# A change to a kernel

A Trainium2 kernel in raw Bass. Each change is traced through the code before it is run; then its result is given, and at the end why.

## The inputs

From the reference program:

~~~python
D_MODEL = 1024
BATCH = 1
SEQ = 512
DEPTH = 2
GRID_W = 64
CTX_LEN = 256
GDN_DK = 128
GDN_DV = 128
GDN_W = D_MODEL // 2
GDN_HEADS = GDN_W // GDN_DV
FNET_W = D_MODEL // 4
FNET_GROUPS = 4
FNET_GDIM = FNET_W // FNET_GROUPS
CONV_W = D_MODEL // 4
CONV_GROUPS = 4
MIX_W = GDN_W + FNET_W + CONV_W
SHORT_CONV = 3
CONV_K = 31
CHUNK = 64
QKV_OFF = 0
Z_OFF = 3 * GDN_W
A_OFF = Z_OFF + GDN_W
B_OFF = A_OFF + 2 * GDN_HEADS
F_OFF = B_OFF + 2 * GDN_HEADS
C_OFF = F_OFF + FNET_W
IN_W = C_OFF + 2 * CONV_W
PEER_HEADS = 8
PEER_NKEYS = 128
PEER_EXPERTS = PEER_NKEYS * PEER_NKEYS
PEER_TOPK = 16
PEER_DQ = 256
PEER_DH = PEER_DQ // 2
PEER_BLOCK = 128
EPS = 1e-6
NEG = -1e30
kernel_name = "hybrid_gdn_fnet_conformer_peer_dit"
_drawn_inputs = setup_inputs
def setup_inputs(seed: int = 0) -> dict:
    key = jax.random.key(seed)
    ks = jax.random.split(key, 24)
    D = D_MODEL
    nrm = lambda k, shape, s: jax.random.normal(k, shape, jnp.float32) * s
    dt = jnp.exp(jax.random.uniform(ks[11], (DEPTH, 2, GDN_HEADS), jnp.float32,
                                    math.log(1e-3), math.log(1e-1)))
    return {
        "x": nrm(ks[0], (BATCH, SEQ, D), 1.0),
        "c": nrm(ks[1], (BATCH, D), 1.0),
        "ctx": nrm(ks[2], (BATCH, CTX_LEN, D), 1.0),
        "c_ctx": nrm(ks[3], (D,), 1.0),
        "w_mod": nrm(ks[4], (DEPTH, D, 6 * D), 0.5 * D ** -0.5),
        "b_mod": nrm(ks[5], (DEPTH, 6 * D), 0.01),
        "norm1": 1.0 + nrm(ks[6], (DEPTH, D), 0.02),
        "norm2": 1.0 + nrm(ks[7], (DEPTH, D), 0.02),
        "w_in": nrm(ks[8], (DEPTH, D, IN_W), D ** -0.5),
        "conv_qkv": nrm(ks[9], (DEPTH, SHORT_CONV, 3 * GDN_W), SHORT_CONV ** -0.5),
        "a_log": jnp.log(jax.random.uniform(ks[10], (DEPTH, 2, GDN_HEADS), jnp.float32, 1.0, 16.0)),
        "dt_bias": dt + jnp.log(-jnp.expm1(-dt)),
        "gdn_norm": 1.0 + nrm(ks[12], (DEPTH, GDN_DV), 0.02),
        "dw_w": nrm(ks[13], (DEPTH, CONV_K, CONV_W), CONV_K ** -0.5),
        "dw_b": nrm(ks[14], (DEPTH, CONV_W), 0.02),
        "gn_w": 1.0 + nrm(ks[15], (DEPTH, CONV_W), 0.02),
        "gn_b": nrm(ks[16], (DEPTH, CONV_W), 0.02),
        "w_out": nrm(ks[17], (DEPTH, MIX_W, D), MIX_W ** -0.5),
        "peer_wq": nrm(ks[18], (DEPTH, D, PEER_HEADS * PEER_DQ), D ** -0.5),
        "peer_keys": nrm(ks[19], (DEPTH, PEER_HEADS, 2, PEER_NKEYS, PEER_DH), PEER_DH ** -0.5),
        "peer_u": nrm(ks[20], (DEPTH, PEER_EXPERTS, D), D ** -0.5),
        "peer_v": nrm(ks[21], (DEPTH, PEER_EXPERTS, D), 1.0),
        "final_norm": 1.0 + nrm(ks[22], (D,), 0.02),
    }
def setup_inputs(seed=0):
    import zlib
    import numpy as np
    out = dict(_drawn_inputs(seed))
    spreads = {}
    factors = {'c_ctx': 2.688,
     'gdn_norm': 3.255,
     'dw_b': 2.849,
     'gn_w': 3.179,
     'gn_b': 3.343,
     'final_norm': 2.821}
    for name, (base, spread) in spreads.items():
        noise = np.random.default_rng([zlib.crc32(name.encode()), seed]).standard_normal(out[name].shape)
        drawn = base * np.exp(spread * noise) if base else spread * noise
        out[name] = __import__('jax').numpy.asarray(drawn.astype(out[name].dtype))
    for name, factor in factors.items():
        out[name] = (out[name] * factor).astype(out[name].dtype)
    return out
~~~

## The kernel

This version passes the check below. Parts that the changes do not touch are left out, as marked.

~~~python
import concourse.bass as bass
from concourse import mybir
from contextlib import ExitStack, contextmanager
FP32 = mybir.dt.float32
U32 = mybir.dt.uint32
ALU = mybir.AluOpType
ACT = mybir.ActivationFunctionType
AXX = mybir.AxisListType.X
P = 128
D = 1024
KD = D // P
SEQ, CTX = 512, 256
T = SEQ + CTX
NT = T // P
NC = CTX // P
DEPTH = 2
# ... lines 17 to 27 left out
PH, NKEYS, TOPK = 8, 128, 16
HP = 2 * PH
SLOTS = PH * TOPK
EPS = 1e-6
# ... lines 32 to 61 left out
def phase(nc, kit, *names, gathers=0):
    with ExitStack() as st:
        kit.phases += 1
        sems = [st.enter_context(nc.semaphore(f"{n}_{kit.phases}")) for n in names]
        yield sems
        for numbers in runs([s.num for s in sems[:gathers]]):
            nc.gpsimd.dma_reset(numbers)
            nc.gpsimd.sem_clear(numbers)
        for numbers in runs([s.num for s in sems[gathers:]]):
            nc.sync.sem_clear(numbers)
        nc.all_engine_barrier()
def linker(eng, sem):
    count = [0]
    def link(ins):
        count[0] += 1
        ins.then_inc(sem, 1)
        eng.wait_ge(sem, count[0])
    return link
# ... lines 80 to 107 left out
            def _(sp):
                sp.dma_start(kit.condT[:], kit.cond_t).then_inc(cond_in, 16)
                for k in range(KD):
                    sp.dma_start(piece(k), mod_weights(kit, 0, 0, k)).then_inc(w_in[k], 16)
                for j in range(MOD_GROUPS):
                    for s in range(2):
                        sp.dma_start(row[32 * j + s:32 * j + s + 1, :], mod_bias(kit, 0, 0, j)).then_inc(bias_in, 16)
                sp.dma_start(kit.cst[:], kit.consts).then_inc(const_in, 16)
                sp.dma_start(kit.prms[:], kit.prm_t).then_inc(prm_in, 16)
                sp.wait_ge(row_ready, MOD_GROUPS)
                for j in range(MOD_GROUPS):
                    sp.dma_start(mod_store(kit, 0, 0, j), row[32 * j:32 * j + 2, :]).then_inc(stored, 16)
                sp.wait_ge(const_in, 16)
                sp.wait_ge(prm_in, 16)
                sp.wait_ge(stored, 16 * MOD_GROUPS)
            @block.scalar
            def _(act):
                act.wait_ge(cond_in, 16)
                nc.scalar.activation(kit.condT[:], kit.condT[:], ACT.Silu).then_inc(cond_ready, 1)
            @block.tensor
            def _(pe):
                pe.wait_ge(cond_ready, 1)
                for k in range(KD):
                    pe.wait_ge(w_in[k], 16)
                    mod_products(nc, kit, 0, piece(k), k).then_inc(prod_ready, 1)
            @block.vector
            def _(dve):
                nc.vector.memset(kit.eps[:, 0:1], EPS)
                nc.vector.memset(kit.eps[:, 1:2], EPS * P)
                dve.wait_ge(bias_in, 32 * MOD_GROUPS)
                dve.wait_ge(prod_ready, KD)
                for j in range(MOD_GROUPS):
                    part = row[32 * j:32 * j + 2, :]
                    nc.vector.tensor_tensor(part, part, kit.ps[32 * j:32 * j + 2, 0, :], ALU.add
                                            ).then_inc(row_ready, 1)
def norm_in(nc, kit, L, hT, qkvT):
    with ExitStack() as mem, phase(nc, kit, "rows_in", "x_in", "scale_ready", "ss_ready", "ms_ready",
# ... lines 145 to 148 left out
        sb = lambda n, s: mem.enter_context(nc.sbuf_tensor(f"n1{n}_{L}", s, FP32))
        piece = lambda k: kit.arena[:, k % MOD_RING * MOD_COLS:(k % MOD_RING + 1) * MOD_COLS]
        row = kit.arena[:, MOD_RING * MOD_COLS:MOD_RING * MOD_COLS + MOD_N]
        sc = sb("sc", [P, 2, D])
# ... lines 153 to 156 left out
        gain, sq = spare[:, NT * D:(NT + 1) * D], spare[:, (NT + 1) * D:(NT + 2) * D]
        ss = sb("ss", [P, 3, NT])
# ... lines 159 to 186 left out
            def _(act):
                act.wait_ge(x_in, 32)
                for t in range(NT):
                    if t:
                        act.wait_ge(ss_ready, t)
                    nc.scalar.activation(sq[:], xb[:, t, :], ACT.Square, accum_out=ss[:, 0, t:t + 1]
                                         ).then_inc(ss_ready, 1)
                act.wait_ge(ms_ready, 1)
                nc.scalar.activation(ss[:, 2, :], ss[:, 1, :], ACT.Sqrt).then_inc(root_ready, 1)
                for t in range(NT):
                    act.wait_ge(turned, t + 1)
                    b = 2 * (t % 2)
                    nc.scalar.activation(hT[:, :, t * P:(t + 1) * P],
                                         ps[:, b:b + 2, :].rearrange("p b (k n) -> p (b k) n", n=P),
                                         ACT.Copy).then_inc(hT_ready, 1)
# ... lines 202 to 230 left out
            def _(pe):
                def add_piece(k):
                    pe.wait_ge(w_in[k], 16)
                    mod_products(nc, kit, 4, piece(k), k).then_inc(mod_prod, 1)
                for t in range(NT):
                    pe.wait_ge(h_ready, t + 1)
                    if t >= 2:
                        pe.wait_ge(hT_ready, t - 1)
                    for k in range(KD):
                        last = nc.tensor.transpose(ps[:, 2 * (t % 2) + k // 4, (k % 4) * P:(k % 4 + 1) * P],
                                                   hb[:, t % 2, k * P:(k + 1) * P], ident)
                    last.then_inc(turned, 1)
                    if L == 0:
                        add_piece(t)
                for k in range(NT, KD if L == 0 else 0):
                    add_piece(k)
def projection(nc, kit, L, first, hT, qkvT, zs, ab, fT, acc):
# ... lines 248 to 254 left out
    RING = 3
    NF = len(chunks)
    NU = 2 * H
    with ExitStack() as mem, phase(nc, kit, "w0", "w1", "w2", "wz_in", "proj_ready", "proj_read", "p_ready",
# ... lines 259 to 263 left out
        sb = lambda n, s: mem.enter_context(nc.sbuf_tensor(f"pj{n}_{L}", s, FP32))
# ... lines 265 to 269 left out
        sq = kit.arena[:, at:at + 2 * T].rearrange("p (c n) -> p c n", c=2)
# ... lines 271 to 285 left out
            def _(sp):
                for c, off in enumerate(chunks):
                    if c >= RING:
                        sp.wait_ge(proj_ready, c - RING + 1)
                    sp.dma_start(w[:, c % RING, :, :], w_d[:, :, off:off + P]).then_inc(w_in[c % RING], 16)
                    if c == RING:
                        sp.dma_start(wz, w_d[:, :, Z_OFF:F_OFF]).then_inc(wz_in, 16)
# ... lines 293 to 448 left out
            def _(pool):
                if first:
                    nc.gpsimd.memset(qkvT[:, 0:H, 0:CTX], 0.0).then_inc(blank, 1)
                nc.gpsimd.memset(lat[:], 0.0).then_inc(padded, 1)
                nc.gpsimd.memset(ctx[:], 0.0).then_inc(padded, 1)
                nc.gpsimd.memset(pick, 0.0).then_inc(padded, 1)
                nc.gpsimd.memset(row_eps[0:NU, :], EPS).then_inc(padded, 1)
                pool.wait_ge(padded, 4)
                nc.gpsimd.memset(pick[:, 0, NU - 1:NU], float(P)).then_inc(padded, 1)
                nc.gpsimd.memset(pick[:, 1, NU - 1:NU], 1.0).then_inc(padded, 1)
                nc.gpsimd.memset(row_eps[0:H, :], EPS * P).then_inc(padded, 1)
def branches(nc, kit, L, first, fT, acc, mixT, ab, gate):
    G = 2 * H
    RING = 5
# ... lines 463 to 465 left out
    with ExitStack() as mem, phase(nc, kit, "rows_in", "e_alog", "arg_ready", "exp_ready", "dft_in", "mean_ready",
# ... lines 467 to 473 left out
        sb = lambda n, s: mem.enter_context(nc.sbuf_tensor(f"cf{n}_{L}", s, FP32))
        sq = sb("sq", [P, 2, T])
# ... lines 476 to 486 left out
        with nc.Block() as block:
# ... lines 488 to 512 left out
            def _(dve):
# ... lines 514 to 548 left out
                if L == 0:
                    dve.wait_ge(mod_bias_in, 32 * MOD_GROUPS)
                    dve.wait_ge(mod_prod, KD)
                    for j in range(MOD_GROUPS):
                        part = row[32 * j:32 * j + 2, :]
                        nc.vector.tensor_tensor(part, part, ps[32 * j:32 * j + 2, 4, :], ALU.add
                                                ).then_inc(mod_rows, 1)
            @block.scalar
            def _(act):
                act.wait_ge(rows_in, 32)
                nc.scalar.activation(alog[:], alog[:], ACT.Exp).then_inc(e_alog, 1)
                for c in range(2):
                    act.wait_ge(cent_ready, c + 1)
                    nc.scalar.activation(sq[:, c, every], acc[:, c, every], ACT.Square).then_inc(sq_ready, 1)
# ... lines 563 to 572 left out
                for c in range(2):
# ... lines 574 to 577 left out
                    last.then_inc(root_ready, 1)
# ... lines 579 to 648 left out
        sb = lambda n, s: mem.enter_context(nc.sbuf_tensor(f"gd{n}_{L}", s, FP32))
# ... lines 650 to 845 left out
                    link(nc.vector.tensor_tensor(qkd[:, t], qkd[:, t], mask("L"), ALU.mult))
# ... lines 847 to 884 left out
                        last = nc.gpsimd.tensor_tensor(rb, mask("L"), g, ALU.mult)
# ... lines 886 to 942 left out
        sb = lambda n, s: mem.enter_context(nc.sbuf_tensor(f"sc{n}_{L}", s, FP32))
# ... lines 944 to 1016 left out
            def _(act):
                for s in range(NCH):
                    if s >= 2:
                        act.wait_ge(s_ready, s - 1)
                    for d in range(2):
                        t, half, R = place(s, d)
                        for h in range(H):
                            last = nc.scalar.activation(tail[R, s % 2, h, :], kt[R, t, h, :], ACT.Copy,
                                                        scale=decs[R, s, 1, h:h + 1])
                    last.then_inc(tail_ready, 1)
            @block.gpsimd
            def _(pool):
                done = 0
                pool.wait_ge(zeroed, 1)
                for s in range(NCH + 1):
                    if s < NCH:
                        if s:
                            pool.wait_ge(state_ready, s)
                        if done:
                            pool.wait_ge(whole2, done)
                        nc.gpsimd.tensor_tensor(Sd[:], S[:], dts[:, s][:, :, :, None].to_broadcast([P, 2, H, P]),
                                                ALU.mult).then_inc(decayed, 1)
                    for c in ready_at.get(s - 1, [])[1:2]:
                        pool.wait_ge(decayed, min(s + 1, NCH))
                        pool.wait_ge(o_ready, s - S0)
                        whole_output(nc.gpsimd, c).then_inc(whole2, 1)
                        done += 1
def gdn_out(nc, kit, L, first, o, zs, mixT, w_out, w_arrived):
    with ExitStack() as mem, phase(nc, kit, "gain_in", "ms_ready", "root_ready", "y_ready", "turned", "copied",
                                   "dve_step") as (
            gain_in, ms_ready, root_ready, y_ready, turned, copied, dve_step):
        sb = lambda n, s: mem.enter_context(nc.sbuf_tensor(f"go{n}_{L}", s, FP32))
        gain = sb("gain", [P, P])
        sq = sb("sq", [P, (NT - first) * H, P])
        ss = sb("ss", [P, 2, (NT - first) * H])
        ps = kit.ps
        y = o[:, first:].rearrange("p t h n -> p (t h) n")
        N = (NT - first) * H
        with nc.Block() as block:
            @block.sync
            def _(sp):
                sp.dma_start(gain[:], kit.gdn_norm[L:L + 1, :].broadcast_to([P, P])).then_inc(gain_in, 16)
                sp.dma_start(w_out[:], kit.w_out[L].rearrange("(k p) n -> p k n", p=P)).then_inc(w_arrived, 16)
            @block.vector
            def _(dve):
                link = linker(dve, dve_step)
                link(nc.vector.tensor_tensor(sq[:], y, y, ALU.mult))
                link(nc.vector.tensor_reduce(ss[:, 0, :], sq[:], AXX, ALU.add))
                nc.vector.tensor_scalar(ss[:, 1, :], ss[:, 0, :], 1.0 / P, EPS, ALU.mult, ALU.add
                                        ).then_inc(ms_ready, 1)
                dve.wait_ge(gain_in, 16)
                link(nc.vector.tensor_tensor(y, y, gain[:, None, :].to_broadcast([P, N, P]), ALU.mult))
                link(nc.vector.tensor_tensor(y, y, zs[:, first:].rearrange("p t (h n) -> p (t h) n", h=H), ALU.mult))
                dve.wait_ge(root_ready, 1)
                link(nc.vector.reciprocal(ss[:, 1, :], ss[:, 0, :]))
                nc.vector.tensor_tensor(y, y, ss[:, 1, :][:, :, None].to_broadcast([P, N, P]), ALU.mult
                                        ).then_inc(y_ready, 1)
            @block.scalar
            def _(act):
                act.wait_ge(ms_ready, 1)
                nc.scalar.activation(ss[:, 0, :], ss[:, 1, :], ACT.Sqrt).then_inc(root_ready, 1)
                for t in range(first, NT):
                    act.wait_ge(turned, t - first + 1)
                    nc.scalar.activation(mixT[:, 0:H, t * P:(t + 1) * P],
                                         ps[:, t % 4, :].rearrange("p (h n) -> p h n", h=H), ACT.Copy
                                         ).then_inc(copied, 1)
            @block.tensor
            def _(pe):
                pe.wait_ge(y_ready, 1)
                for t in range(first, NT):
                    if t - first >= 4:
                        pe.wait_ge(copied, t - first - 3)
                    for h in range(H):
                        last = nc.tensor.transpose(ps[:, t % 4, h * P:(h + 1) * P], o[:, t, h, :], kit.c("ident"))
                    last.then_inc(turned, 1)
SCORE_SEMS = ["ss_ready", "ms_ready", "root_ready", "h_ready", "h_turned", "hT_ready", "q_ready", "q_copied", "s_ready",
              "s_copied", "picked", "top_ready", "soft_ready", "num_ready", "eid_ready"]
class Scoring:
    def __init__(self, nc, kit, L, before, sems, dve_step, bufs):
        self.nc, self.kit, self.L, self.before = nc, kit, L, before
        (self.ss_ready, self.ms_ready, self.root_ready, self.h_ready, self.h_turned, self.hT_ready, self.q_ready,
         self.q_copied, self.s_ready, self.s_copied, self.picked, self.top_ready, self.soft_ready, self.num_ready,
         self.eid_ready) = sems
        self.link = linker(nc.vector, dve_step)
        self.ss, self.hT, self.q_sb, self.s_sb, self.keysT = (bufs[n] for n in ("ss", "hT", "q", "s", "keysT"))
# ... lines 1102 to 1104 left out
        self.gain, self.rest = self.eq[:, 0:D], self.eq[:, D:D + TOPK * TOPK]
# ... lines 1106 to 1109 left out
    def square(self, j, x):
        self.nc.scalar.activation(self.kit.hc[:, j % 2, :], x, ACT.Square, accum_out=self.ss[:, 0:1]
                                  ).then_inc(self.ss_ready, 1)
    def root(self, j):
        self.nc.scalar.wait_ge(self.ms_ready, j - self.before + 1)
        self.nc.scalar.activation(self.ss[:, 2:3], self.ss[:, 1:2], ACT.Sqrt).then_inc(self.root_ready, 1)
# ... lines 1116 to 1157 left out
    def norm(self, j):
        self.nc.vector.wait_ge(self.ss_ready, j - self.before + 1)
        self.nc.vector.tensor_scalar(self.ss[:, 1:2], self.ss[:, 0:1], 1.0 / D, EPS, ALU.mult, ALU.add
                                     ).then_inc(self.ms_ready, 1)
    def modulate(self, j, x, mod_in, rows):
        nc, link = self.nc, self.link
        nc.vector.wait_ge(self.root_ready, j - self.before + 1)
        link(nc.vector.reciprocal(self.ss[:, 3:4], self.ss[:, 2:3]))
        if rows:
            nc.vector.wait_ge(mod_in, 48 * rows)
# ... lines 1168 to 1170 left out
        link(nc.vector.scalar_tensor_tensor(out=h, in0=x, scalar=self.ss[:, 3:4], in1=self.mod[:, 0, :],
                                            op0=ALU.mult, op1=ALU.mult))
# ... lines 1173 to 1175 left out
        nc, link = self.nc, self.link
# ... lines 1177 to 1197 left out
        nc, link = self.nc, self.link
# ... lines 1199 to 1204 left out
        nc, link = self.nc, self.link
# ... lines 1206 to 1225 left out
def mix_out(nc, kit, L, tiles, mixT, qkvT, zs, w, w_arrived, wq_in):
# ... lines 1227 to 1230 left out
    with ExitStack() as mem, phase(nc, kit, "gates_in", "x0", "x1", "prod_ready", "gated", "sum_ready", "stored0",
                                   "stored1", "keys_in", "mod_in", "dve_step", *SCORE_SEMS) as (
            gates_in, x0, x1, prod_ready, gated, sum_ready, stored0, stored1, keys_in, mod_in, dve_step, *score_sems):
        x_in, stored = [x0, x1], [stored0, stored1]
        sb = lambda n, s, t=FP32: mem.enter_context(nc.sbuf_tensor(f"mo{n}_{L}", s, t))
# ... lines 1236 to 1245 left out
        bufs = {"mod": part(2 * D).rearrange("p (a n) -> p a n", a=2), "eq": part(D + 2 * TOPK * TOPK),
# ... lines 1247 to 1257 left out
        sc = Scoring(nc, kit, L, 0, score_sems, dve_step, bufs)
        def store(sp, i):
            t = tiles[i]
            sp.wait_ge(sum_ready, 2 * (i + 1))
            sp.dma_start(kit.x_d[t * P:(t + 1) * P, :], xb[:, i % 2, :]).then_inc(stored[i % 2], 16)
        with nc.Block() as block:
            @block.sync
            def _(sp):
                for g in range(2):
                    sp.dma_start(gates[:, g, :], mod_row(kit, L, g, 2)).then_inc(gates_in, 16)
                for i, t in enumerate(tiles):
# ... lines 1269 to 1272 left out
                    if i >= 2:
                        sp.wait_ge(stored[b], 16 * (i // 2))
                        if i == 2:
                            sp.wait_ge(sc.h_ready, 1)
                    sp.dma_start(xb[:, b, :], rows).then_inc(x_in[b], 16)
                    if i == 0:
                        sp.dma_start(bufs["mod"][:, 0, :], mod_row(kit, L, s0, 4)).then_inc(mod_in, 16)
                        sp.dma_start(sc.gain, kit.norm2[L:L + 1, :].broadcast_to([P, D])).then_inc(mod_in, 16)
                        sp.dma_start(bufs["mod"][:, 1, :], mod_row(kit, L, s0, 3)).then_inc(mod_in, 16)
                    if i == 1:
# ... lines 1283 to 1286 left out
                        sp.dma_start(bufs["keysT"].rearrange("p h n -> p (h n)"), kit.keys_t[L]).then_inc(keys_in, 16)
# ... lines 1288 to 1290 left out
                for b in range(2):
                    sp.wait_ge(stored[b], 16 * ((len(tiles) + 1 - b) // 2))
            @block.tensor
            def _(pe):
                def product(q):
                    i, half = divmod(q, 2)
                    t = tiles[i]
                    if q >= 2:
                        pe.wait_ge(gated, q - 1)
                    for k in range(KD):
                        last = nc.tensor.matmul(ps[:, q % 2, :], mixT[:, k, t * P:(t + 1) * P],
                                                w[:, k, half * 512:(half + 1) * 512], start=k == 0, stop=k == KD - 1)
                    last.then_inc(prod_ready, 1)
                pe.wait_ge(w_arrived, 16)
                for q in range(FIRST):
                    product(q)
                sc.turn_h(0)
                pe.wait_ge(wq_in, 32)
                pe.wait_ge(keys_in, 16)
                for m in range(HP + 1):
                    if m < HP:
                        sc.query(0, m)
                    if m >= 1:
                        sc.scores(0, m - 1)
                    if m in BETWEEN:
                        product(BETWEEN[m])
                for q in range(FIRST + len(BETWEEN), HALVES):
                    product(q)
            @block.scalar
            def _(act):
                act.wait_ge(sum_ready, 2)
                sc.square(0, xb[:, 0, :])
                sc.root(0)
                sc.hT_copy(0)
                for m in range(HP + 1):
                    if m < HP:
                        sc.query_copy(0, m)
                    if m >= 1:
                        sc.scores_copy(0, m - 1)
                sc.exponentials(0)
            @block.vector
            def _(dve):
                def add(q):
                    i, half = divmod(q, 2)
                    cols = slice(half * 512, (half + 1) * 512)
                    if half == 0:
                        dve.wait_ge(x_in[i % 2], 16 * (i // 2 + 1))
# ... lines 1338 to 1352 left out
                for h in range(PH):
# ... lines 1354 to 1358 left out
                    elif h == 6:
# ... lines 1360 to 1372 left out
def peer(nc, kit, L, first):
    tiles = list(range(first, NT))
    N = len(tiles)
    nxt = L + 1 if L + 1 < DEPTH else None
# ... lines 1377 to 1382 stand in the diff
    C_AT = P_AT + Q_STEP + 2
    N_AT = [C_AT + 2 * Q_STEP * 3 + 1, C_AT + 2 * Q_STEP * 7 + 1]
    E_AT = N_AT[1] + 12
    stream = lambda j: int(tiles[j] >= NC)
    fresh = lambda j: j == 0 or stream(j) != stream(j - 1)
    loads = lambda j: j == 1 or j >= 1 and fresh(j)
    n_loads = lambda j: sum(loads(i) for i in range(j + 1))
    n_fresh = lambda j: sum(fresh(i) for i in range(j + 1))
    table = kit.experts.rearrange("l e d -> (l e) d")
# ... lines 1392 to 1403 stand in the diff
        hc, eid, gw = kit.hc, kit.eid, kit.gw
        xr, gate_c = sb("xr", [P, D]), sb("gc", [P, D])
        eb = sb("eb", [P, RING, 2 * D])
        dot_out, act_v, ge = sb("dot", [P, D]), sb("act", [P, 2, SLOTS]), sb("ge", [P, 2, SLOTS])
        diag = sb("diag", [P, DIAGS, P])
        mod = sb("mod", [P, 2, D])
        bufs = {"mod": mod[:], "keysT": keysT[:], "eq": sb("eq", [P, D + 2 * TOPK * TOPK])[:], "hT": sb("hT", [P, KD, P])[:],
                "q": sb("q", [P, 2, P])[:], "s": sb("s", [P, 4, P])[:], "sv": sb("sv", [P, HP, TOPK])[:],
                "sif": sb("sif", [P, HP, TOPK])[:], "fv": sb("fv", [P, PH, TOPK])[:], "gn": sb("gn", [P, PH, TOPK])[:],
# ... lines 1413 to 1419 stand in the diff
        mod_at = lambda k: (k - 20) // 4 if k >= 20 and (k - 20) % 4 == 0 and (k - 20) // 4 < MODS else -1
# ... lines 1421 to 1426 stand in the diff
            @block.sync
            def _(sp):
                def fetch(j):
                    if loads(j):
# ... lines 1431 to 1433 left out
                        sp.dma_start(mod[:, 0, :], mod_row(kit, L, s, 4)).then_inc(mod_in, 16)
                        sp.dma_start(sc.gain, kit.norm2[L:L + 1, :].broadcast_to([P, D])).then_inc(mod_in, 16)
                        sp.dma_start(mod[:, 1, :], mod_row(kit, L, s, 3)).then_inc(mod_in, 16)
                    if j >= 2:
                        sp.wait_ge(sc.h_ready, j - 1)
                    sp.dma_start(xr[:], x_t[tiles[j]]).then_inc(row_in, 16)
                def modulation(r):
                    if r >= 2:
                        sp.wait_ge(mod_stored, 16 * MOD_GROUPS * (r - 1))
# ... lines 1443 to 1446 left out
                    for n in range(KD * r, KD * (r + 1)):
                        if n >= 2:
                            sp.wait_ge(mod_used, n - 1)
                        sp.dma_start(mod_w[:, n % 2, :], mod_weights(kit, nxt, r, n % KD)).then_inc(mw_in[n % 2], 16)
                def modulation_store(r):
                    sp.wait_ge(mod_rows, MOD_GROUPS * (r + 1))
# ... lines 1453 to 1467 stand in the diff
                        if i + 1 < N:
                            sp.wait_ge(sc.h_ready, i + 1)
                        sp.dma_start(xr[:], x_t[tiles[i]]).then_inc(xc_in, 16)
                    if i == 0:
                        for r in range(MOD_ROUNDS if nxt else 0):
                            modulation(r)
                            if r >= 1:
# ... lines 1475 to 1480 stand in the diff
            def _(pool):
                for g in range(SLOTS * N):
                    j, k = divmod(g, SLOTS)
                    if k == 0 and j:
                        pool.wait_ge(sc.eid_ready, j)
                    if g >= RING:
                        pool.wait_ge(summed, g - RING + 1)
                    nc.gpsimd.indirect_dma_start(
                        eb[:, g % RING, :], None, table,
                        bass.IndirectOffsetOnAxis(eid[:, j % 2, k:k + 1], 0)).then_inc(e_in[g % RING], 16)
                for r in range(RING):
                    pool.wait_ge(e_in[r], 16 * ((SLOTS * N + RING - 1 - r) // RING))
            @block.vector
            def _(dve):
                def dot(g):
                    j, k = divmod(g, SLOTS)
                    dve.wait_ge(e_in[g % RING], 16 * (g // RING + 1))
                    if g:
                        dve.wait_ge(dotted, g)
                    nc.vector.tensor_tensor_reduce(out=dot_out[:], in0=eb[:, g % RING, 0:D], in1=hc[:, j % 2, :],
                                                   scale=1.0, scalar=0.0, op0=ALU.mult, op1=ALU.add,
                                                   accum_out=act_v[:, j % 2, k:k + 1]).then_inc(dotted, 1)
                def coefficients(g):
                    j, k = divmod(g, SLOTS)
                    dve.wait_ge(gelu_ready, g + 1)
                    if g >= DIAGS:
                        dve.wait_ge(summed, g - DIAGS + 1)
                    nc.vector.tensor_scalar(diag[:, g % DIAGS, :], ident, ge[:, j % 2, k:k + 1],
                                            gw[:, j % 2, k:k + 1], ALU.mult, ALU.mult).then_inc(diag_ready, 1)
                def residual(j):
                    dve.wait_ge(summed, SLOTS * (j + 1))
                    dve.wait_ge(xc_in, 16 * (j + 1))
                    dve.wait_ge(gate_in, 16 * n_fresh(j))
                    dve.wait_ge(dotted, min(SLOTS * (j + 1) + R_AT + 1, SLOTS * N))
# ... lines 1515 to 1522 stand in the diff
                    elif k == H_AT + 2:
                        sc.modulate(j, xr[:], mod_in, n_loads(j) if loads(j) else 0)
                    q = pair_at(k, P_AT)
# ... lines 1526 to 1530 left out
                    for half in range(2):
                        side, at = divmod(k - N_AT[half], 6)
                        if 0 <= side < 2:
                            if at == 0:
                                sc.place_of(half, side)
                            elif at == 2:
                                sc.key_there(half, side)
                            elif at == 4:
# ... lines 1539 to 1541 left out
                    elif k == E_AT - 1:
                        sc.softmax(j)
                    elif k == E_AT:
                        sc.expert_number(j)
                def mod_add(r):
                    dve.wait_ge(mod_bias_in[r % 2], 32 * MOD_GROUPS * (r // 2 + 1))
                    dve.wait_ge(mod_used, KD * (r + 1))
                    for j in range(MOD_GROUPS):
                        part = row[32 * j:32 * j + 2, r % 2, :]
                        nc.vector.tensor_tensor(part, part, ps[32 * j:32 * j + 2, 2 + r % 2, :], ALU.add
                                                ).then_inc(mod_rows, 1)
                for i in range(N + 1):
                    for k in steps(i):
                        g = i * SLOTS + k
                        if i < N:
                            dot(g)
                        if i == 0 and mod_done(k) >= 0:
                            mod_add(mod_done(k))
                        if i + 1 < N:
                            piece(i + 1, k)
                        if i < N:
# ... lines 1563 to 1568 stand in the diff
                    j, k = divmod(g, SLOTS)
                    act.wait_ge(dotted, g + 1)
                    if k == 0 and j >= 2:
                        act.wait_ge(diag_ready, SLOTS * (j - 1))
                    nc.scalar.activation(ge[:, j % 2, k:k + 1], act_v[:, j % 2, k:k + 1], ACT.Gelu_apprx_tanh
                                         ).then_inc(gelu_ready, 1)
                def piece(j, k):
                    if k == H_AT:
                        act.wait_ge(row_in, 16 * j)
                        if j >= 2:
                            act.wait_ge(dotted, (j - 1) * SLOTS)
                            act.wait_ge(sc.h_turned, j - 1)
# ... lines 1581 to 1586 stand in the diff
                        sc.query_copy(j, q)
                    if 1 <= q <= HP:
# ... lines 1589 to 1599 stand in the diff
                    j, k = divmod(g, SLOTS)
                    if k == 0 and j:
                        pe.wait_ge(y_gated, j)
                    pe.wait_ge(diag_ready, g + 1)
                    for half in range(2):
                        last = nc.tensor.matmul(ps[:, half, :], diag[:, g % DIAGS, :],
                                                eb[:, g % RING, D + half * 512:D + (half + 1) * 512],
                                                start=k == 0, stop=k == SLOTS - 1)
                    last.then_inc(summed, 1)
                def mod_product(n):
                    r, at = divmod(n, KD)
                    if at == 0:
                        pe.wait_ge(sc.hT_ready, 1)
                        if r == 2:
                            pe.wait_ge(mod_rows, MOD_GROUPS)
                    pe.wait_ge(mw_in[n % 2], 16 * (n // 2 + 1))
                    mod_products(nc, kit, 2 + r % 2, mod_w[:, n % 2, :], at).then_inc(mod_used, 1)
                def piece(j, k):
                    if k == H_AT + 4:
                        if j == 2 and nxt:
                            pe.wait_ge(mod_rows, MOD_GROUPS * MOD_ROUNDS)
                        sc.turn_h(j)
                    q = pair_at(k, Q_AT)
                    if 0 <= q < HP:
                        if q == 0 and j == 1:
                            pe.wait_ge(keys_in, 16)
# ... lines 1626 to 1628 left out
                for i in range(N + 1):
                    for k in steps(i):
                        g = i * SLOTS + k
                        if i + 1 < N:
                            piece(i + 1, k)
                        if i == 0 and mod_at(k) >= 0:
# ... lines 1635 to 1682 stand in the diff
        sb = lambda n, s, t=FP32: mem.enter_context(nc.sbuf_tensor(n, s, t))
        kit.ps = mem.enter_context(nc.psum_tensor("ps", [P, 8, 512], FP32))
        kit.arena = sb("arena", [P, KD * HP * P])
        kit.wq = kit.arena[:, :].rearrange("p (k n) -> p k n", k=KD)
        kit.cst = sb("cst", [P, IOTA_AT + TOPK])
        kit.iota = kit.cst[:, IOTA_AT:]
        kit.eps = sb("eps", [P, 2])
        kit.prms = sb("prm", [P, DEPTH, NPRM])
        kit.condT = sb("condT", [P, KD, 2])
        kit.hc = sb("hc", [P, 2, D])
        kit.eid = sb("eid", [P, 2, SLOTS], U32)
        kit.gw = sb("gw", [P, 2, SLOTS])
        kit.x_d = nc.dram_tensor("x_rows", [T, D], FP32, kind="Internal").ap()
        kit.mod_d = nc.dram_tensor("mod_rows", [DEPTH, 2, 6 * D], FP32, kind="Internal").ap()
        begin(nc, kit)
        for L in layers:
            last = L == DEPTH - 1
            first = NC if last else 0
            kit.prm = kit.prms[:, L, :]
            with ExitStack() as lay, nc.semaphore(f"w_out_in_{L}") as w_arrived, \
                    nc.semaphore(f"wq_in_{L}") as wq_in:
                sl = lambda n, s: lay.enter_context(nc.sbuf_tensor(f"{n}_{L}", s, FP32))
                hT = sl("hT", [P, KD, T])
# ... lines 1706 to 1710 left out
                with ExitStack() as cv:
                    sc = lambda n, s: cv.enter_context(nc.sbuf_tensor(f"{n}_{L}", s, FP32))
                    fT, acc = sc("fT", [P, 2, T]), sc("acc", [P, 2, T])
                    projection(nc, kit, L, first, hT, qkvT, zs, ab, fT, acc)
                    branches(nc, kit, L, first, fT, acc, hT, ab, gate)
                o = qkvT[:, 2 * H:3 * H, :].rearrange("p a b -> p (a b)").rearrange("p (t h n) -> p t h n", t=NT, h=H)
                with ExitStack() as gd:
                    sg = lambda n, s: gd.enter_context(nc.sbuf_tensor(f"{n}_{L}", s, FP32))
                    us = kit.arena[:, 0:2 * NT * GW].rearrange("p (s h n) -> p s h n", s=T // CHUNK, h=H)
# ... lines 1720 to 1722 left out
                    decs, dts = sg("decs", [P, T // CHUNK, 2, H]), sg("dts", [P, T // CHUNK, 2, H])
                    gdn_tiles(nc, kit, L, first, hT, qkvT, gate, kt, us, wT, qkd, decs, dts)
                    gdn_scan(nc, kit, L, first, qkvT, kt, us, wT, qkd, decs, dts, o)
                w_out = sl("w_out", [P, KD, D])
                gdn_out(nc, kit, L, first, o, zs, hT, w_out, w_arrived)
                mix_out(nc, kit, L, list(range(first, NT)), hT, qkvT, zs, w_out, w_arrived, wq_in)
                lay.close()
# ... lines 1730 to 1736 stand in the diff
    same = i // CHUNK == j // CHUNK
    c = {"ident": i == j, "L0": same & (i <= j), "L1": same & (i >= j), "M0": same & (i > j),
         "M1": same & (i < j), "CH0": (i < CHUNK) & (j >= 0), "CH1": (i >= CHUNK) & (j >= 0),
         "ones": np.ones((P, P)), "gmean": (i // 64 == j // 64) / 64.0}
# ... lines 1741 to 1748 left out
    cst = np.concatenate([np.asarray(c[k], np.float32) for k in CONSTS]
                         + [np.concatenate(two[k], axis=1).astype(np.float32) for k in PACKED] + [np.broadcast_to(np.arange(TOPK, dtype=np.float32), (P, TOPK))], axis=1)
# ... lines 1751 to 1767 left out
    kit = Kit()
    kit.x, kit.ctx, kit.cond_t, kit.prm_t, kit.keys_t = a["x"], a["ctx"], a["cond_t"], a["prm_t"], a["keys_t"]
    kit.w_mod, kit.b_mod, kit.norm1, kit.norm2 = a["w_mod"], a["b_mod"], a["norm1"], a["norm2"]
    kit.w_in, kit.a_log, kit.dt_bias = a["w_in"], a["a_log"], a["dt_bias"]
    kit.gdn_norm, kit.w_out = a["gdn_norm"], a["w_out"]
    kit.peer_wq, kit.experts = a["peer_wq"], a["experts"]
    kit.final_norm, kit.consts, kit.dft_l, kit.dft_c = a["final_norm"], a["consts"], a["dft_l"], a["dft_c"]
    kit.out = out
# ... lines 1776 to 1790 left out
~~~

## The check

Each version is built for the chip and then run in the instruction-level simulator with its race detector on. The run must end, and the outputs must be finite and agree with the reference within bounds. A version can fail by a data race, a semaphore race, a deadlock, NaN or inf, wrong values, a read of memory that it has not written, or a refusal by the build. The simulator fills memory that was never written with NaN and refuses most reads of bytes that still belong to an earlier tile.

## Change 1, to the kernel above

~~~diff
--- before.py
+++ after.py
@@ -1377,6 +1377,7 @@
     RING = 6 if nxt else 8
     DIAGS = 3
     R_AT = 0
+    F_AT = 2
     H_AT = 8
     Q_AT, Q_STEP = 20, 5
     P_AT = Q_AT + 2 * Q_STEP - 2
@@ -1392,12 +1393,13 @@
     x_t = kit.x_d.rearrange("(t p) n -> t p n", p=P)
     names = (["e%d" % i for i in range(RING)]
              + ["dotted", "gelu_ready", "diag_ready", "summed", "keys_in", "row_in", "mod_in", "xc_in", "gate_in",
-                "y_gated", "x_ready", "x_saved", "dve_step", "mw0", "mw1", "mod_used", "mod_rows", "mod_bias0",
+                "y_gated", "x_ready", "x_saved",
+                "last_in", "last_sum", "last_mean", "last_root", "y_ready", "dve_step", "mw0", "mw1", "mod_used", "mod_rows", "mod_bias0",
                 "mod_bias1", "mod_stored"])
     with ExitStack() as mem, phase(nc, kit, *names, *SCORE_SEMS, gathers=RING) as sems:
         e_in = sems[:RING]
-        (dotted, gelu_ready, diag_ready, summed, keys_in, row_in, mod_in, xc_in, gate_in, y_gated, x_ready, x_saved,
-         dve_step, mw0, mw1, mod_used, mod_rows, mod_bias0, mod_bias1, mod_stored) = sems[RING:RING + 20]
+        (dotted, gelu_ready, diag_ready, summed, keys_in, row_in, mod_in, xc_in, gate_in, y_gated, x_ready, x_saved, last_in, last_sum, last_mean, last_root, y_ready,
+         dve_step, mw0, mw1, mod_used, mod_rows, mod_bias0, mod_bias1, mod_stored) = sems[RING:RING + 25]
         mw_in, mod_bias_in = [mw0, mw1], [mod_bias0, mod_bias1]
         sb = lambda n, s, t=FP32: mem.enter_context(nc.sbuf_tensor(f"pe{n}_{L}", s, t))
         keysT = sb("keysT", [P, HP, P])
@@ -1413,7 +1415,7 @@
                 "num": sb("num", [P, 2, SLOTS])[:], "placef": sb("placef", [P, SLOTS])[:], "ss": sb("ss", [P, 4])[:],
                 "gsum": sb("gsum", [P, 2, PH])[:], "si": sb("si", [P, HP, TOPK], U32)[:],
                 "fi": sb("fi", [P, PH, TOPK], U32)[:], "place": sb("place", [P, SLOTS], U32)[:]}
-        sc = Scoring(nc, kit, L, 1, sems[RING + 20:], dve_step, bufs)
+        sc = Scoring(nc, kit, L, 1, sems[RING + 25:], dve_step, bufs)
         MODS = MOD_ROUNDS * KD if nxt else 0
         mod_w = sb("mw", [P, 2, MOD_COLS]) if nxt else None
         row = sb("mrow", [P, 2, MOD_N]) if nxt else None
@@ -1421,6 +1423,10 @@
         mod_done = lambda k: mod_at(k - 2) // KD if mod_at(k - 2) >= 0 and mod_at(k - 2) % KD == KD - 1 else -1
         ps = kit.ps
         ident = kit.c("ident")
+        final = L + 1 == DEPTH
+        last_gain = sb("lg", [P, D]) if final else None
+        ls = sb("ls", [P, 4])
+        yr = bufs["hT"].rearrange("p k n -> p (k n)") if final else xr[:]
         pair_at = lambda k, at: (k - at) // Q_STEP if k >= at and (k - at) % Q_STEP == 0 else -1
         steps = lambda i: range(SLOTS if i < N else R_AT + 1)
         with nc.Block() as block:
@@ -1453,15 +1459,22 @@
                     for j in range(MOD_GROUPS):
                         sp.dma_start(mod_store(kit, nxt, r, j), row[32 * j:32 * j + 2, r % 2, :]
                                      ).then_inc(mod_stored, 16)
+                if final:
+                    sp.dma_start(last_gain[:], kit.final_norm.rearrange("(a n) -> a n", a=1).broadcast_to([P, D])
+                                 ).then_inc(last_in, 16)
                 for i in range(N + 1):
                     if i >= 1:
                         sp.wait_ge(x_ready, i)
-                        sp.dma_start(x_t[tiles[i - 1]], xr[:]).then_inc(x_saved, 16)
-                        sp.wait_ge(x_saved, 16 * i)
+                        if not final:
+                            sp.dma_start(x_t[tiles[i - 1]], xr[:]).then_inc(x_saved, 16)
+                            sp.wait_ge(x_saved, 16 * i)
                     if i == 0:
                         sp.dma_start(keysT[:].rearrange("p h n -> p (h n)"), kit.keys_t[L]).then_inc(keys_in, 16)
                     if i + 1 < N:
                         fetch(i + 1)
+                    if final and i >= 1:
+                        sp.wait_ge(y_ready, i)
+                        sp.dma_start(kit.out[0, (i - 1) * P:i * P, :], yr).then_inc(x_saved, 16)
                     if i < N:
                         if fresh(i):
                             sp.dma_start(gate_c[:], mod_row(kit, L, stream(i), 5)).then_inc(gate_in, 16)
@@ -1475,6 +1488,8 @@
                                 modulation_store(r - 1)
                         if nxt:
                             modulation_store(MOD_ROUNDS - 1)
+                if final:
+                    sp.wait_ge(x_saved, 16 * N)
                 if nxt:
                     sp.wait_ge(mod_stored, 16 * MOD_GROUPS * MOD_ROUNDS)
             @block.gpsimd
@@ -1515,8 +1530,20 @@
                     nc.vector.tensor_tensor(dot_out[:], gate_c[:], ps[:, 0:2, :].rearrange("p b n -> p (b n)"),
                                             ALU.mult).then_inc(y_gated, 1)
                     dve.wait_ge(y_gated, j + 1)
-                    nc.vector.tensor_tensor(xr[:], xr[:], dot_out[:], ALU.add).then_inc(x_ready, 1)
+                    if final and j:
+                        dve.wait_ge(x_saved, 16 * j)
+                    nc.vector.tensor_tensor(yr, xr[:], dot_out[:], ALU.add).then_inc(x_ready, 1)
                     dve.wait_ge(x_ready, j + 1)
+                def last_mean_of(j):
+                    dve.wait_ge(last_sum, j + 1)
+                    nc.vector.tensor_scalar(ls[:, 1:2], ls[:, 0:1], 1.0 / D, EPS, ALU.mult, ALU.add
+                                            ).then_inc(last_mean, 1)
+                def last_scale(j):
+                    dve.wait_ge(last_root, j + 1)
+                    sc.link(nc.vector.reciprocal(ls[:, 3:4], ls[:, 2:3]))
+                    dve.wait_ge(last_in, 16)
+                    nc.vector.scalar_tensor_tensor(out=yr, in0=yr, scalar=ls[:, 3:4], in1=last_gain[:],
+                                                   op0=ALU.mult, op1=ALU.mult).then_inc(y_ready, 1)
                 def piece(j, k):
                     if k == H_AT:
                         sc.norm(j)
@@ -1563,6 +1590,13 @@
                             coefficients(g)
                         if k == R_AT and i >= 1:
                             residual(i - 1)
+                        if final and i >= 1 and k == F_AT + 2:
+                            last_mean_of(i - 1)
+                        elif final and i >= 1 and k == F_AT + 4:
+                            last_scale(i - 1)
+                if final:
+                    last_mean_of(N - 1)
+                    last_scale(N - 1)
             @block.scalar
             def _(act):
                 def gelu(g):
@@ -1581,6 +1615,8 @@
                         sc.square(j, xr[:])
                         sc.root(j)
                     elif k == H_AT + 6:
+                        if final and j >= 2:
+                            act.wait_ge(x_saved, 16 * (j - 1))
                         sc.hT_copy(j)
                     q = pair_at(k, Q_AT)
                     if 0 <= q < HP:
@@ -1589,11 +1625,26 @@
                         sc.scores_copy(j, q - 1)
                     if k == N_AT[1] + 2:
                         sc.exponentials(j)
+                def last_square(j):
+                    act.wait_ge(x_ready, j + 1)
+                    if j:
+                        act.wait_ge(last_mean, j)
+                    nc.scalar.activation(hc[:, j % 2, :], yr, ACT.Square, accum_out=ls[:, 0:1]).then_inc(last_sum, 1)
+                def last_root_of(j):
+                    act.wait_ge(last_mean, j + 1)
+                    nc.scalar.activation(ls[:, 2:3], ls[:, 1:2], ACT.Sqrt).then_inc(last_root, 1)
                 for i in range(N):
                     for k in range(SLOTS):
                         gelu(i * SLOTS + k)
+                        if final and i >= 1 and k == F_AT:
+                            last_square(i - 1)
+                        elif final and i >= 1 and k == F_AT + 3:
+                            last_root_of(i - 1)
                         if i + 1 < N:
                             piece(i + 1, k)
+                if final:
+                    last_square(N - 1)
+                    last_root_of(N - 1)
             @block.tensor
             def _(pe):
                 def add_slot(g):
@@ -1635,48 +1686,6 @@
                             mod_product(mod_at(k))
                         if i < N:
                             add_slot(g)
-def final_norm(nc, kit):
-    N = NT - NC
-    with ExitStack() as mem, phase(nc, kit, "gain_in", "x_in", "ss_ready", "ms_ready", "root_ready", "y_ready",
-                                   "stored", "dve_step") as (
-            gain_in, x_in, ss_ready, ms_ready, root_ready, y_ready, stored, dve_step):
-        sb = lambda n, s: mem.enter_context(nc.sbuf_tensor(f"fn{n}", s, FP32))
-        gain = sb("gain", [P, D])
-        x = sb("x", [P, N, D])
-        sq = sb("sq", [P, D])
-        ss = sb("ss", [P, 2, N])
-        with nc.Block() as block:
-            @block.sync
-            def _(sp):
-                sp.dma_start(x[:], kit.x_d[CTX:T, :].rearrange("(t p) n -> p t n", p=P)).then_inc(x_in, 16)
-                sp.dma_start(gain[:], kit.final_norm.rearrange("(a n) -> a n", a=1).broadcast_to([P, D])
-                             ).then_inc(gain_in, 16)
-                for t in range(N):
-                    sp.wait_ge(y_ready, t + 1)
-                    sp.dma_start(kit.out[0, t * P:(t + 1) * P, :], x[:, t, :]).then_inc(stored, 16)
-                sp.wait_ge(stored, 16 * N)
-            @block.scalar
-            def _(act):
-                act.wait_ge(x_in, 16)
-                for t in range(N):
-                    if t:
-                        act.wait_ge(ss_ready, t)
-                    nc.scalar.activation(sq[:], x[:, t, :], ACT.Square, accum_out=ss[:, 0, t:t + 1]
-                                         ).then_inc(ss_ready, 1)
-                act.wait_ge(ms_ready, 1)
-                nc.scalar.activation(ss[:, 0, :], ss[:, 1, :], ACT.Sqrt).then_inc(root_ready, 1)
-            @block.vector
-            def _(dve):
-                link = linker(dve, dve_step)
-                dve.wait_ge(ss_ready, N)
-                nc.vector.tensor_scalar(ss[:, 1, :], ss[:, 0, :], 1.0 / D, EPS, ALU.mult, ALU.add
-                                        ).then_inc(ms_ready, 1)
-                dve.wait_ge(gain_in, 16)
-                dve.wait_ge(root_ready, 1)
-                link(nc.vector.reciprocal(ss[:, 1, :], ss[:, 0, :]))
-                for t in range(N):
-                    nc.vector.scalar_tensor_tensor(out=x[:, t, :], in0=x[:, t, :], scalar=ss[:, 1, t:t + 1],
-                                                   in1=gain[:], op0=ALU.mult, op1=ALU.mult).then_inc(y_ready, 1)
 def backbone(nc, kit, layers=range(DEPTH)):
     kit.phases = 0
     with ExitStack() as mem:
@@ -1730,7 +1739,6 @@
                 peer(nc, kit, L, first)
                 nc.sync.sem_clear(w_arrived)
                 nc.sync.sem_clear(wq_in)
-        final_norm(nc, kit)
 def constants():
     import numpy as np
     i, j = np.arange(P)[:, None], np.arange(P)[None, :]
~~~

### Trace

1. The diff, hunk by hunk.
- `F_AT = 2`: a slot index for the new work.
- Five semaphores (`last_in`, `last_sum`, `last_mean`, `last_root`, `y_ready`) are added; the slice goes from 20 to 25.
- `Scoring` takes `sems[RING + 25:]`.
- New buffers `lg` (last layer only) and `ls`. `yr` is the flattened `bufs["hT"]` in the last layer and `xr[:]` otherwise.
- SP: loads the gain, drops the store to `x_t` in the last layer, and writes `kit.out` from `yr` after the next fetch, with a final wait.
- DVE: `residual` writes `yr`; `last_mean_of` and `last_scale` are added at slots 4 and 6 and after the loop.
- ACT: a wait before `hT_copy`; `last_square` and `last_root_of` at slots 2 and 5 and after the loop; `hc` is scratch.
- The `final_norm` phase and its call go.

2. Unpacking. The old list is `dotted` to `x_saved` (12) plus `dve_step` to `mod_stored` (8), 20 in all. The new names sit between these in the same order in both `names` and the tuple, making 25, and the 15 score names follow. At RING 8 the phase holds 8+25+15 = 48 semaphores. Indices agree.

3. Shapes and names. For L=1, first=2, tiles=[2,3,4,5], N=4, `nxt` is None and RING=8. `bufs["hT"]` is [P,8,128], and the flat view is [P,1024], matching `xr`, `dot_out`, `lg` and half of `eb`. All new vector operands are fp32 SBUF tiles, with a [P,1] scalar. `hc`, `final`, `ls` and `yr` are defined before the block. `kit.out[0, (i-1)*P:i*P, :]` for i=1..4 covers rows 0..511, which are tiles 2..5 less the context. This matches the removed code.

4. Space. Layer 1 gains 4 KiB for `lg`. Its peer buffers then come to about 119 KiB; with the arena (64), `hc` (8), `eid` and `gw` (2), that is 193 KiB plus constants and parameters. The packed constants' width is left out, so the total cannot be formed exactly. The nine named matrices would be 4.5 KiB. Layer 0 has two fewer ring slots (16 KiB less), but carries `mod_w` and `mrow`; 24 modulation slots suggest 2048 columns, so 16+4 KiB, about 119 KiB as well. Layer 0 grows only by `ls`, 16 bytes. No overflow of the roughly 208 KiB is indicated.

5. Does `residual(j)` overwrite `hT` while PE still reads it? At i=1, slot 0, DVE runs `residual(0)` and writes `yr`. PE read `hT` for tile index 1 in `query` at i=0, slots 20 to 95. `residual` begins with `dve.wait_ge(summed, SLOTS * (j + 1))`, here 128, incremented by the slot 127 matmul, later in PE's program. The Trainium skill's TensorE page states that matmuls start and complete in program order, so the queries have finished. The picks and expert numbers already computed on DVE also depend on those queries. Closed; the same holds at i=2 and 3. At i=4 the last queries were at i=2.

6. Does the next `hT_copy` overwrite `yr` before it is stored? At i=1, slot 14, ACT runs `hT_copy(2)` after `act.wait_ge(x_saved, 16 * (j - 1))`, that is 16. The first output DMA supplies that. At i=2, j=3, 32 is the count after two. At i=0, j=1, nothing has been put in `yr`. SP issues the output DMA only after `y_ready` i, so DVE's last write is also behind it. Closed.

7. Does `residual(j)` overwrite the previous output? `if final and j: dve.wait_ge(x_saved, 16 * j)`: j=1 needs 16, j=3 needs 48. Output DMA number j is issued in SP's trip i=j, one trip before. Could two output DMAs mix their increments? DMA i+1 needs `y_ready` i+1, behind `residual(i)`, which waits for 16*i. Only one is in flight. No partial count can satisfy a wait.

8. `xr` without the store. At i=1 SP waits `x_ready` 1, then `fetch(2)` overwrites `xr`. The add that increments `x_ready` is the last reader of `xr`, and it increments on completion. It also waited on `xc_in`, so the previous load has landed. After `h_ready` i+1, `xr` takes tile i's row again for the residual, as before. No store reads `xr` any more in this layer. Its x rows in DRAM are only read. Closed.

9. `hc` as scratch. In trip i ACT's `last_square(i-1)` writes `hc[:, (i-1)%2]`. At i=1 this is half 0; the dots of tile 1 read half 1. The dots of tile 0 read half 0, but `residual(0)` waited `dotted` ≥ 129, so they are complete before `x_ready` 1. At slot 8 `sc.square(2)` writes half 0 again. Between the two, `last_root_of(0)` waits `last_mean` 1, which DVE issues only after `last_sum` 1, so the first write is complete. `modulate(2)` comes after that square. After the loop, `last_square(3)` writes half 1, after `dotted` ≥ min(513, 512) = 512. Closed.

10. The `ls` columns.
- Column 0: `last_square(j)` waits `last_mean` ≥ j, after the previous read.
- Column 1: `last_mean_of(j)` follows `last_scale(j-1)` on DVE, which waited `last_root` ≥ j, after ACT's read.
- Column 2: `last_root_of(j)` waits `last_mean` ≥ j+1, issued after the linked reciprocal of j-1 finished.
- Column 3: is the reciprocal of j ordered behind the scaling of j-1, which has no DVE wait of its own? `y_ready` j leads to output DMA j, and `residual(j)` waited `x_saved` 16*j. Ordered.
All four are written before they are read.

11. In-place scaling. `last_scale` reads and writes `yr` elementwise. DVE waited `x_ready` for the add; ACT's square is behind `last_root`. The gain has `last_in` 16, with only one DMA on that semaphore. `sc.link` is the same counter that `Scoring` uses, on the same engine, so its counts stay consecutive.

12. Deadlock, trip i=1. DVE slot 0: dot, coefficients (ACT's `gelu(128)` is free to run), then `residual(0)`, which yields `x_ready` 1. ACT reaches slot 2 after `gelu(130)`, squares, and yields `last_sum` 1. DVE slot 4 gets its coefficients from `gelu(132)`, after the square, then `last_mean_of(0)`. ACT slot 5: `gelu(133)` needs dot 133, issued at DVE slot 5 after the mean; then the root. DVE slot 6: `gelu(134)`, then `last_scale(0)`, `y_ready` 1. SP has passed `x_ready` 1 and `fetch(2)`, which waits `h_ready` 1 from i=0. It then stores, feeding ACT's slot 14. `square(2)` at slot 8 finds its row already loaded, since the fetch precedes the `y_ready` wait. SP then waits `h_ready` 2, from slot 10. No cycle.

13. Trip i=3: `i + 1 < N` is false, so there is no fetch and no `h_ready` wait. SP stores output 3 and loads tile 3's row. Tail i=4: `residual(3)` waits 48 and yields `x_ready` 4. ACT after its loop squares; DVE takes the mean; ACT takes the root; DVE scales. SP waits `y_ready` 4, stores the last 128 rows, then `x_saved` 64 = 16*N before the phase clears. Counts match.

14. Layer 0. `final` is false, so `yr = xr[:]`, `residual` writes `xr` as before, and the store with its wait stays. The new semaphores are unused and are cleared. Values in layer 1: sum of squares/1024 + EPS, sqrt, reciprocal, times gain, on the fp32 residual. This is the removed phase's arithmetic, with no DRAM round trip.

15. Weighing. The riskiest access is the reuse of `hT` as `yr`, between PE's queries, DVE's residual, the output DMA and ACT's next copy. It is closed by `summed`, `x_saved` 16*j and `x_saved` 16*(j-1). The remaining doubts are space and left-out lines, and neither points to a fault. The forecast is that the version passes.

Verdict before the run: it passes the check (chance of passing: 90 in 100).

### Result

The version passed the check. It also gave the right result on a Trainium2 chip.

## Why change 1 passed

A near version deadlocked:

~~~text
DeadlockException: Deadlock detected!
simulate(): machine quiescent with 48 timeline(s) still parked — deadlock:
  core 0 I-27052: parked on SemWait { wait: SyncWait { sync_type: semaphore, id: 110, ant_name: Some("y_ready_17"), wait_mode: sem_ge_imm, wait_value: Some(1), wait_reg: None }, receive_overhead_ns: 0 }
  core 0 I-27625: parked on SemWait { wait: SyncWait { sync_type: semaphore, id: 137, ant_name: Some("summed_17"), wait_mode: sem_ge_imm, wait_value: Some(132), wait_reg: None }, receive_overhead_ns: 8 }
[cut]
~~~

From that version to this one (the hunks that bear on the fault; 7 others are left out):

~~~diff
--- before.py
+++ after.py
@@ -1620,5 +1630,6 @@
                     if j:
                         act.wait_ge(last_mean, j)
-                    nc.scalar.activation(hc[:, j % 2, :], xr[:], ACT.Square, accum_out=ls[:, 0:1]).then_inc(last_sum, 1)
+                    nc.scalar.activation(hc[:, j % 2, :], yr, ACT.Square, accum_out=ls[:, 0:1]).then_inc(last_sum, 1)
+                def last_root_of(j):
                     act.wait_ge(last_mean, j + 1)
                     nc.scalar.activation(ls[:, 2:3], ls[:, 1:2], ACT.Sqrt).then_inc(last_root, 1)
@@ -1628,8 +1639,11 @@
                         if final and i >= 1 and k == F_AT:
                             last_square(i - 1)
+                        elif final and i >= 1 and k == F_AT + 3:
+                            last_root_of(i - 1)
                         if i + 1 < N:
                             piece(i + 1, k)
                 if final:
                     last_square(N - 1)
+                    last_root_of(N - 1)
             @block.tensor
             def _(pe):
~~~

The easiest place to break is the order in which ACT and DVE meet the new per-tile norm work inside the slot loop. DVE issues `last_mean_of(0)` in trip i=1 at slot 4, behind `coefficients(131)` and `coefficients(132)`, which need gelus 131 and 132 from ACT.

In the near version `last_square` itself went on to `act.wait_ge(last_mean, j + 1)` at slot 2. ACT had then issued gelus only to 130, so `gelu_ready` stood at 131. `coefficients(131)` needs 132, and the mean that would free ACT lies behind it. That is a cycle.

The message fits. `summed_17` is wanted at 132, so the product for g=131 (slot 3 of trip i=1) never came. The parked wait is likely Pool's `g - RING + 1` for g=139. `y_ready_17` is still wanted at 1, because the first scale never ran. The message does not print the ACT and DVE waits; they follow from the code.

The passing version keeps the square at slot 2 and puts the root in `last_root_of` at `F_AT + 3`, slot 5. By then ACT has issued gelus through 133, enough for DVE to reach the mean. The deciding rule comes from the code: a wait in one engine's stream must not precede work that its own producer needs.

The trace in hindsight. Step 12 decided it: it walks slots 2, 4, 5 and 6 on both engines and finds the gelus that DVE needs ahead of the root, which is the exact point where the near version stuck. Steps 5 to 7 close the reuse of `hT` as `yr`; steps 9 and 10 close `hc` and `ls`, and their counts recompute. Step 4 rested on left-out constants and on a guess of 2048 columns for `mod_w`; the build's acceptance settles that space doubt.

To carry over. When work that passes between two engines is woven into a loop where they already exchange per-slot results, list for each new wait what its producer must first receive from the waiting engine, and check that those instructions stand before the wait.
